# A change to a kernel

A Trainium2 kernel in raw Bass. Each change is traced through the code before it is run; then its result is given, and at the end why.

## The inputs

From the reference program:

~~~python
D_MODEL = 1024
BATCH = 1
SEQ = 512
DEPTH = 1
D_MIX = D_MODEL
D_A = D_MIX // 2
D_B = D_MIX - D_A
CHUNK = 128
H_A = 4
HD_A = D_A // H_A
H_B = 4
HD_B = D_B // H_B
CONV_W = 31
D_FF = 4 * D_MODEL
IN_COLS = 2 * D_A + 2 * D_B
EPS = 1e-6
HEAD_DIM = 64
DSA_HEADS = 8
DIFF_HEADS = 4
DIFF_DIM = 64
IDX_HEADS = 8
IDX_DIM = 64
TOPK_MAX = 256
D_FF_2 = 4 * D_MODEL
ROPE_THETA = 10000.0
Q_BLOCK = 128
NEG = -1e30
DSA_W = DSA_HEADS * HEAD_DIM
DIFF_W = DIFF_HEADS * 2 * DIFF_DIM
MIX_W = DSA_W + DIFF_W
IN_SIZES = (DSA_W, DSA_W, DSA_W,
            IDX_HEADS * IDX_DIM, IDX_DIM, IDX_HEADS,
            DIFF_W, DIFF_W, DIFF_W)
IN_COLS_2 = int(sum(IN_SIZES))
SPLIT_POINTS = tuple(int(v) for v in np.cumsum(IN_SIZES)[:-1])
f32 = jnp.float32
_drawn_inputs = setup_inputs
def setup_inputs(seed=0):
    out = dict(first_inputs(seed))
    for name, value in second_inputs(seed + 1).items():
        if name != "x":
            out[name + "_2"] = value
    return out
def setup_inputs(seed=0):
    import zlib
    import numpy as np
    out = dict(_drawn_inputs(seed))
    spreads = {}
    factors = {'sgu_ln_g': 9.54,
     'sgu_ln_b': 23.607,
     'conv_ln_b': 3.391,
     'g_post_mix_2': 3.989,
     'g_pre_mlp_2': 12.617,
     'g_post_mlp_2': 45.136,
     'g_diff_sub_2': 12.129,
     'lambda_q1_2': 43.528,
     'lambda_k1_2': 200.0,
     'lambda_q2_2': 2.781,
     'sgu_b': 3.059}
    for name, (base, spread) in spreads.items():
        noise = np.random.default_rng([zlib.crc32(name.encode()), seed]).standard_normal(out[name].shape)
        drawn = base * np.exp(spread * noise) if base else spread * noise
        out[name] = __import__('jax').numpy.asarray(drawn.astype(out[name].dtype))
    for name, factor in factors.items():
        out[name] = (out[name] * factor).astype(out[name].dtype)
    return out
~~~

## The kernel

This version passes the check below. Parts that the changes do not touch are left out, as marked.

~~~python
from contextlib import ExitStack
import math
import numpy as np
import concourse.bass as bass
from concourse import mybir
F32 = mybir.dt.float32
F32R = mybir.dt.float32r
ALU = mybir.AluOpType
ACT = mybir.ActivationFunctionType
P = 128
D = 1024
S = 512
KT = D // P
TB = S // P
FF = 4 * D
FT = FF // P
FH = FT // 2
TAPS = 31
PAD = TAPS - 1
POOL_TAPS = 10
HEADS = 8
HD = 64
# ... lines 23 to 25 left out
NEG = -1e30
TAKEN = -3e38
LAM_INIT = 0.8 - 0.6 * math.exp(0.0)
IDX_SCALE = (8 ** -0.5) * (64 ** -0.5)
# ... lines 30 to 35 stand in the diff
C_OUT1 = C_U + 4
C_FF1 = C_OUT1 + 8
C_IDXK = C_FF1 + 4 * FH
C_QI = C_IDXK + 1
# ... lines 40 to 43 left out
C_QK = C_VA + 4
C_OUT2 = C_QK + 8
C_FF2 = C_OUT2 + 8
CHUNKS = C_FF2 + 4 * FH
E_V, E_U, E_OUT1 = 8, 12, 16
E_FF1 = E_OUT1 + 16
E_P2 = E_FF1 + 2 * FH
# ... lines 51 to 56 left out
DIFF_TILES = DIFF_HEADS * TB
PAIRS = HEADS // 2
TILES = DIFF_TILES + PAIRS * TB
SPREAD_AT = {14: 0, 15: 1, 19: 2, 20: 3}
HIGH_AT = {16: 0, 17: 1, 19: 2, 20: 3}
# ... lines 62 to 67 stand in the diff
QK_EVICTED = (0, 0, 0, 1, 2, 3, 4, 6)
MOVES_AFTER = {C_QK + 10: 6, C_QK + 12: 7, C_QK + 13: 8, C_QK + 15: 9}
def part_at(n):
    if n < 10:
# ... lines 72 to 75 left out
def pieces_at(n):
    if n < min(PIECES):
        return range(0)
    first = sum(PIECES.get(m, 3) for m in range(min(PIECES), n))
    return range(first, first + PIECES.get(n, 3))
# ... lines 81 to 87 left out
def score_columns(n):
    tb = n % TB
    return slice(P, 3 * P) if tb == 1 else slice(0, (tb + 1) * P)
# ... lines 91 to 96 left out
for _name, _n in (("norm1", 8), ("norm2", 8), ("final", 8), ("pre_mix", 8), ("post_mix", 8),
                  ("pre_mlp", 8), ("conv_b", 4), ("conv_g", 4), ("conv_lb", 4),
                  ("diff_g", 1), ("sgu_g", 4), ("sgu_lb", 4), ("conv_w", 4 * TAPS)):
    COLS[_name] = _at
    _at += _n
# ... lines 102 to 107 stand in the diff
        place = [nc.sbuf_base + (-nc.sbuf_base) % 64]
        def size(shape):
            return 4 * int(np.prod(shape[1:]))
        def at(name, shape, dt, offset):
            return nc.alloc_sbuf_tensor_at(name, shape, dt, offset=offset)
        def sb(name, shape, dt=F32):
            offset = place[0]
            place[0] += size(shape) + (-size(shape)) % 32
            return at(name, shape, dt, offset)
        def sem(name):
            return ctx.enter_context(nc.semaphore(name))
        x = sb("x", [P, KT, S])
        xh_at = place[0]
        xh = sb("xh", [P, KT, S], F32R)
        xl_at = place[0]
# ... lines 123 to 128 stand in the diff
        ul_at = place[0]
        ul = sb("ul", [P, FH, S], F32R)
        ident = sb("ident", [P, P])
        ones = sb("ones", [P, P])
# ... lines 133 to 137 left out
        rb = sb("rb", [P, S])
        ss = sb("ss", [P, S])
        sq = [sb(f"sq{i}", [P, S]) for i in range(2)]
        sd = sb("sd", [P, 8])
        totals = sb("totals", [P, TB])
        row_squares = sb("row_squares", [P, 8])
        row_bias = sb("row_bias", [P, TB])
        row_factor = sb("row_factor", [P, 8])
# ... lines 146 to 152 stand in the diff
        mvs = sb("mvs", [P, TB, 8])
        stats = sb("stats", [P, TB, 8])
        max8 = sb("max8", [P, 3, 8])
        wnat = sb("wnat", [P, TB, 32])
# ... lines 157 to 160 left out
        nlam = sb("nlam", [P, 8])
        behind = place[0]
        half = FH // 2 * S * 4
        ug = at("ug", [P, 4, S], F32, uh_at + half)
# ... lines 165 to 170 left out
        rows = at("rows", [P, NROWS], F32, behind)
        mix_shift = at("mix_shift", [P, 4, P], F32, behind + 4 * NROWS)
        gpad = at("gpad", [P, 4, PAD + S], F32, behind + 7296)
        qi = at("qi", [P, 4, S], F32, uh_at)
        ka = at("ka", [P, 4, S], F32, uh_at)
        qd = at("qd", [P, 4, S], F32, uh_at + 8192)
        kd = at("kd", [P, 4, S], F32, uh_at + 16384)
        qa = at("qa", [P, 4, S], F32, uh_at + 24576)
        va = at("va", [P, TB, 512], F32, ul_at)
        vd = at("vd", [P, TB, 512], F32, ul_at + 8192)
        ropey = at("ropey", [P, 2, 2, S], F32, ul_at + 16384)
        probs4 = at("probs4", [P, 4, S], F32, ul_at + 24576)
        ym = at("ym", [P, KT, S], F32, uh_at + 8192)
        y0 = at("y0", [P, TB, 512], F32, behind)
        post = at("post", [P, D], F32, behind + 8192)
# ... lines 186 to 191 stand in the diff
        sinr = at("sinr", [P, S], F32, behind + 12288)
        probs5 = at("probs5", [P, S], F32, behind + 8192)
        probs6 = at("probs6", [P, S], F32, behind + 14336)
        probs = [probs4[:, i] for i in range(4)] + [probs5[:], probs6[:]]
        pT = [[tmp[3], vd[:, 0]], [tmb[2], vd[:, 1]]]
        turn_bank = [3, 0]
        relus = [sq[0], sq[1], tmb[2], tmp[3]]
        kept = [tmb[0], tmb[1], rb, vd[:, 2]]
        assert behind + 16384 <= nc.sbuf_usable_end, (behind + 16384, nc.sbuf_usable_end)
        bank = [ctx.enter_context(nc.psum_tensor(f"bank{i}", [P, S], F32)) for i in range(8)]
# ... lines 202 to 211 left out
        raw_loaded = [sem(f"raw_loaded{i}") for i in range(SLOTS)]
        high_ready, split_ready, chunk_done = sem("high_ready"), sem("split_ready"), sem("chunk_done")
# ... lines 214 to 216 left out
        sums_done, totals_ready, sd_ready, rn_ready, bc_done, bc_used = (
            sem("sums_done"), sem("totals_ready"), sem("sd_ready"), sem("rn_ready"), sem("bc_done"), sem("bc_used"))
        xh_ready, xl_ready, sq_ready, sq_added = sem("xh_ready"), sem("xl_ready"), sem("sq_ready"), sem("sq_added")
        xg_ready, x1_ready, part_done, conv_pool = sem("xg_ready"), sem("x1_ready"), sem("part_done"), sem("conv_pool")
        x1_kept, tap_ready, first_even_done = sem("x1_kept"), sem("tap_ready"), sem("first_even_done")
        evacuated, down_out = sem("evacuated"), sem("down_out")
        dve_chain = sem("dve_chain")
        sig_ready, glu_ready, conv_step = sem("sig_ready"), sem("glu_ready"), sem("conv_step")
        centered, cm_ready, head_sq, silu_ready = (
            sem("centered"), sem("cm_ready"), sem("head_sq"), sem("silu_ready"))
        u_ready, v_stats, v_std, v_factor, v_normed = (
            sem("u_ready"), sem("v_stats"), sem("v_std"), sem("v_factor"), sem("v_normed"))
        mix_sums, mix_shifts, mixed, mix_shifted, mix_used = (
            sem("mix_sums"), sem("mix_shifts"), sem("mixed"), sem("mix_shifted"), sem("mix_used"))
# ... lines 231 to 236 stand in the diff
        tables_scaled, rope_step, rope_ready = sem("tables_scaled"), sem("rope_step"), sem("rope_ready")
        rope_moved = [sem("rope_moved_even"), sem("rope_moved_odd")]
        ki_ready, ki_moved, wi_transposed, wnat_ready = (
            sem("ki_ready"), sem("ki_moved"), sem("wi_transposed"), sem("wnat_ready"))
        logit_done, relu_out, score_step, top_step = (
            sem("logit_done"), sem("relu_out"), sem("score_step"), sem("top_step"))
        scores_done, shifted, exp_done, probs_ready, turned, pT_ready, pv_done, o_kept = (
            sem("scores_done"), sem("shifted"), sem("exp_done"), sem("probs_ready"), sem("turned"),
            sem("pT_ready"), sem("pv_done"), sem("o_kept"))
        lam_exp, eps_scaled = sem("lam_exp"), sem("eps_scaled")
        ym_gained, y_scaled, x4_ready, x4_kept = (
            sem("ym_gained"), sem("y_scaled"), sem("x4_ready"), sem("x4_kept"))
        post_loaded, x4_turned, x4_moved, rows_done = (
            sem("post_loaded"), sem("x4_turned"), sem("x4_moved"), sem("rows_done"))
        first_squares, first_bias, first_gained, last_squares, last_root, last_factor, last_gained, first_scaled = (
# ... lines 252 to 257 stand in the diff
        @block.sync
        def _(sp):
            stream = a["wstream"]
            for k in range(KT):
                if k == 0:
                    sp.dma_start(raw[0][:, 0:512], stream[0][:, 0:512]).then_inc(half_loaded, 16)
                sp.dma_start(x[:, k], a["xT"][k]).then_inc(x_loaded[k], 16)
                if k == 3:
                    sp.dma_start(raw[0][:, 512:], stream[0][:, 512:]).then_inc(raw_loaded[0], 16)
                if k == 4:
                    sp.dma_start(raw[1][:], stream[1]).then_inc(raw_loaded[1], 16)
            for c in (2, 3):
                sp.dma_start(raw[c][:], stream[c]).then_inc(raw_loaded[c], 16)
            def load_rounds(first, last):
                with sp.Fori(first, last) as i:
                    for c in range(SLOTS):
                        sp.wait_ge(split_ready, i * SLOTS + (c - SLOTS + 1))
                        sp.dma_start(raw[c][:], stream[bass.ds(i * SLOTS + c, 1), :, :].rearrange("a p n -> (a p) n")
                                     ).then_inc(raw_loaded[c], 16)
            def load(n):
                sp.wait_ge(split_ready, n - SLOTS + 1)
                sp.dma_start(raw[n % SLOTS][:], stream[n]).then_inc(raw_loaded[n % SLOTS], 16)
            def move_rope(g, dst, m):
                sp.wait_ge(rope_ready, g + 1)
                if g == 7:
                    sp.wait_ge(logit_done, 24)
                for hh in range(4):
                    for part in range(2):
                        p0 = 64 * (hh % 2) + 32 * part
# ... lines 287 to 293 stand in the diff
                    g = MOVES_AFTER[n]
                    move_rope(g, (qa, ka)[g % 2], (g - 6) // 2)
            load_rounds(moving + 3, CHUNKS // SLOTS)
            for n in range(CHUNKS // SLOTS * SLOTS, CHUNKS):
                load(n)
            def store(t, d):
                ds = slice(512 * d, 512 * d + 512)
                sp.dma_start(a["out"][t][:, ds], x4rows[:, t, ds]).then_inc(stored, 16)
            for t in range(TB):
                sp.wait_ge(result, t + 1)
                store(t, 1)
                if t:
                    sp.wait_ge(pool_result, t)
# ... lines 307 to 311 left out
        def _(pool):
# ... lines 313 to 327 left out
            def high(c):
                nc.gpsimd.tensor_scalar(wh[c][:], raw[c][:], 1.0, 1.0, ALU.mult, ALU.mult).then_inc(high_ready, 1)
            def low(c):
                nc.gpsimd.tensor_tensor(wl[c][:], raw[c][:], wh[c][:].bitcast(F32), ALU.subtract
                                        ).then_inc(split_ready, 1)
# ... lines 333 to 354 left out
            def split_rounds(first, last):
                with pool.Fori(first, last) as i:
                    for c in range(SLOTS):
                        pool.wait_ge(raw_loaded[c], i * 16 + 16)
                        pool.wait_ge(chunk_done, i * SLOTS + (c - SLOTS + 1))
                        pool.sem_inc(slot_open, 1)
                        high(c)
                        pool.wait_ge(high_ready, i * SLOTS + (c + 1))
                        low(c)
# ... lines 364 to 382 left out
            def conv_taps(n):
                for t in range(pool_taps[0], pool_taps[0] + n):
                    src, w = gpad[:, 3, t:t + S], col("conv_w", 3 * TAPS + t)
# ... lines 386 to 396 left out
            def x4_squares():
# ... lines 398 to 400 left out
                for k in range(2, KT):
                    pool.wait_ge(sq_ready, done + k + 1)
                    pool.wait_ge(sq_added, done + k)
                    nc.gpsimd.tensor_tensor(ss[:], ss[:], sq[k % 2][:], ALU.add).then_inc(sq_added, 1)
# ... lines 405 to 408 left out
                           C_OUT1 + 3: (lambda: head_low(1), ),
                           C_OUT1 + 4: (lambda: conv_taps(POOL_TAPS - 8),),
                           C_OUT1 + 6: (lambda: head_low(2),)}
            for n in range(SLOTS, C_FF1):
# ... lines 413 to 420 stand in the diff
                    head_low2(0)
                    head_low2(1)
            split_rounds(last_round + 1, (C_FF2 + 3) // SLOTS)
            second_round = (C_FF2 + 3) // SLOTS
# ... lines 425 to 428 left out
            split_rounds(second_round + 1, CHUNKS // SLOTS)
# ... lines 430 to 436 left out
        def _(pe):
            mm = nc.tensor.matmul
            def three(out, wh_, wl_, mh, ml, start, stop):
                mm(out, wh_, mh, start=start, stop=False)
                mm(out, wh_, ml, start=False, stop=False)
                return mm(out, wl_, mh, start=False, stop=stop)
            def chunk_transposed(s, out, mh, ml, operand=None, tiles0=0, start=True, stop=True, hooks={},
                                 tokens=slice(0, S)):
                for k in range(8):
                    if operand is not None:
                        pe.wait_ge(operand[0], operand[1] + k + 1)
                    ks = slice(k * P, k * P + P)
                    last = three(out, wh[s][:, ks], wl[s][:, ks], mh[:, tiles0 + k, tokens], ml[:, tiles0 + k, tokens],
                                 start and k == 0, stop and k == 7)
                    if k in hooks:
                        hooks[k]()
                last.then_inc(chunk_done, 1)
# ... lines 454 to 473 left out
            def several(n0, banks, tiles0, between=None, evacuated_before=None, lag=0):
                for turn in range(8 + lag * (len(banks) - 1)):
                    for c, b in enumerate(banks):
# ... lines 477 to 480 left out
                        ks = slice(k * P, k * P + P)
# ... lines 482 to 516 left out
            def head_sums(h):
                at = 4 * (h % 2)
# ... lines 519 to 666 left out
            def feed_first(c0, e0, xl0, i, squares, together, between=None):
                several(c0, range(together), xl0, between, evacuated_before=e0 - 4)
                sums_at, spread_at = (0, 2) if i == 5 else (2, 4)
                norms = {sums_at: lambda: norm_sums(i, ss, 0, sq_added, squares),
                         spread_at: lambda: norm_spread(i)}
                for c in range(together, 4):
                    pe.wait_ge(split_ready, c0 + c + 1)
                    pe.wait_ge(evacuated, e0 + c - 3)
# ... lines 675 to 688 stand in the diff
                        pe.wait_ge(split_ready, dn0 + c + 1)
                        if kk == 0 and h:
                            pe.wait_ge(down_out, 8 * h + o - 1)
                        chunk_transposed((dn0 + c) % SLOTS, bank[4 + o][:], uh, ul, tiles0=8 * kk,
                                         operand=(ul_ready, ul0 + h * FH + 8 * kk) if o == 0 else None,
                                         start=kk == 0, stop=kk == 1)
                    with pe.Fori(1, 4) as r:
                        for c in range(4):
                            o, kk = divmod(c, 2)
                            pe.wait_ge(split_ready, r * 4 + (dn0 + c + 1))
                            if kk == 0:
                                pe.wait_ge(down_out, r * 2 + (8 * h + o - 1))
# ... lines 701 to 828 left out
            def project_part(c, k0, k1):
                out, slot = bank[QK_BANKS[c]], (C_QK + c) % SLOTS
# ... lines 831 to 833 left out
                for k in range(k0, k1):
                    ks = slice(k * P, k * P + P)
# ... lines 836 to 910 left out
            for h in range(2):
                up0 = C_FF2 + 2 * FH * h
# ... lines 913 to 924 left out
        def _(act):
# ... lines 926 to 1030 left out
            for k in range(KT):
                act.wait_ge(x1_ready, k + 1)
                A(xh[:, k], x1_bank[k % 4][:], ACT.Copy, scale=col("norm2", k)).then_inc(xh_ready, 1)
                A(x[:, k], x1_bank[k % 4][:], ACT.Copy).then_inc(x1_kept, 1)
                act.wait_ge(x1_kept, k + 1)
# ... lines 1036 to 1041 stand in the diff
                for h in range(2):
                    with act.Fori(0, FH // 4) as r:
                        for c in range(4):
                            act.wait_ge(evacuated, r * 4 + (e0 + h * FH + c + 1))
                            if u0 or h:
                                act.wait_ge(ul_ready, r * 4 + (u0 + h * FH + c - 3))
# ... lines 1048 to 1054 stand in the diff
                A(xh[:, k], x[:, k], ACT.Copy, scale=fgp[:, k:k + 1]).then_inc(xh_ready, 1)
                square(x[:, k])
                square(x[:, k], scale=col("final", k))
# ... lines 1058 to 1060 left out
            act.wait_ge(lam_dots, 2)
            A(nlam[:, 2:4], nlam[:, 0:2], ACT.Exp).then_inc(lam_exp, 1)
            act.wait_ge(tables_scaled, 2)
            norm_rb(6, rb)
            norm_rb(7, rb2)
            def move_rope(g, dst, m):
# ... lines 1067 to 1109 left out
            def exp(n):
                diff, h, tb = tile_of(n)
                N = (tb + 1) * P
                for e in range(2):
                    slot = 2 * (n % 3) + e
# ... lines 1115 to 1143 left out
            def step(n):
# ... lines 1145 to 1169 left out
                if n > DIFF_TILES + TB and n % TB == 1 or n == TILES:
                    pair = (n - DIFF_TILES - 1) // TB - (n != TILES)
# ... lines 1172 to 1230 left out
        def _(dve):
            V = nc.vector
            chain = [0]
            def link(ins):
                chain[0] += 1
                ins.then_inc(dve_chain, 1)
                dve.wait_ge(dve_chain, chain[0])
            def mul(out, p, q):
                return V.tensor_tensor(out, p, q, ALU.mult)
# ... lines 1240 to 1300 left out
            def conv(taps):
                for i in range(steps[0], steps[0] + taps):
                    j, t = DVE_TAPS[i]
                    first = t - (POOL_TAPS if j == 3 else 0)
# ... lines 1305 to 1308 left out
                    acc = conv_acc[i % 2][:]
                    src = gpad[:, j, t:t + S]
# ... lines 1311 to 1317 left out
                    else:
                        out = (conv_o if t % 2 else conv_a)[:, j % 2] if t >= TAPS - 2 else acc
                        ins = V.scalar_tensor_tensor(out=out, in0=src, scalar=w, in1=acc, op0=ALU.mult, op1=ALU.add)
# ... lines 1321 to 1497 left out
            def hidden(h, e0, u0, up0, b0=0):
                with dve.Fori(0, FH // 4) as r:
                    for c in range(4):
                        dve.wait_ge(chunk_done, r * 4 + (up0 + c + 1))
                        if u0 or h:
                            dve.wait_ge(uh_ready, r * 4 + (u0 + h * FH + c - 3))
                        V.scalar_tensor_tensor(out=tmp[c][:], in0=bank[b0 + c][:], scalar=0.0, in1=rb[:], op0=ALU.max,
                                               op1=ALU.mult).then_inc(evacuated, 1)
                        dve.wait_ge(uh_ready, r * 4 + (u0 + h * FH + c + 1))
# ... lines 1507 to 1530 stand in the diff
                    add_square(ss, True)
                    add_square(ss2, True)
# ... lines 1533 to 1542 stand in the diff
            link(mul(stats[:, 0, 0:4], rn[:, 0:4], NB[:, 4:8]))
            mul(rn[:, 4:8], stats[:, 0, 0:4], rn[:, 0:4]).then_inc(second_mean, 1)
            dve.wait_ge(sd_ready, 8)
            link(V.reciprocal(stats[:, 1, 0:4], sd[:, 4:8]))
            mul(rn1[:], stats[:, 1, 0:4], rn[:, 0:4]).then_inc(rn_ready, 2)
            dve.wait_ge(bc_done, 7)
            dve.wait_ge(tables_loaded, 32)
            mul(cosr[:], cosr[:], NB[:]).then_inc(tables_scaled, 1)
            mul(sinr[:], sinr[:], NB[:]).then_inc(tables_scaled, 1)
            dve.wait_ge(tables_scaled, 2)
            dve.wait_ge(lam_dots, 2)
            dve.wait_ge(chunk_done, C_IDXK + 1)
# ... lines 1555 to 1591 left out
            def index_scores(i0):
                for i in range(i0, i0 + 4):
# ... lines 1594 to 1600 left out
                    else:
                        dve.wait_ge(score_step, i)
                        ins = V.scalar_tensor_tensor(out=work[:, tb, 0:N], in0=relus[i % 4][:, 0:N], scalar=w,
# ... lines 1604 to 1652 left out
            def shift(n):
# ... lines 1654 to 1658 left out
                for e in range(2):
                    slot = 2 * (n % 3) + e
                    dve.wait_ge(scores_done, 2 * (n + (tb == 0)) + e + 1)
                    V.tensor_tensor_reduce(out=probs[slot][:, 0:N], in0=bank[4 + e][:, score_columns(n)], in1=m,
                                           scale=-ATT_SCALE, scalar=3e38, op0=ALU.add, op1=ALU.min,
                                           accum_out=soft[:, slot:slot + 1]).then_inc(shifted, 1)
            def normalise(n):
                diff, h, tb = tile_of(n)
                N = (tb + 1) * P
                slot = 2 * (n % 3)
# ... lines 1669 to 1689 left out
            def step(n):
# ... lines 1691 to 1718 left out
                if n > DIFF_TILES + TB and n % TB == 2:
                    pair = (n - DIFF_TILES) // TB - 1
# ... lines 1721 to 1818 left out
def kernel(**inputs):
# ... lines 1820 to 1825 left out
    def tiles(w, n):
# ... lines 1827 to 1843 left out
    at = np.cumsum([0, 512, 512, 512, 512, 64, 8, 512, 512, 512])
# ... lines 1845 to 1858 left out
    rows = [f["sgu_b"], f["lambda_q1_2"], f["lambda_k1_2"], f["lambda_q2_2"],
# ... lines 1860 to 1881 left out
~~~

## The check

Each version is built for the chip and then run in the instruction-level simulator with its race detector on. The run must end, and the outputs must be finite and agree with the reference within bounds. A version can fail by a data race, a semaphore race, a deadlock, NaN or inf, wrong values, a read of memory that it has not written, or a refusal by the build. The simulator fills memory that was never written with NaN and refuses most reads of bytes that still belong to an earlier tile.

## Change 1, to the kernel above

~~~diff
--- before.py
+++ after.py
@@ -30,6 +30,10 @@
 ATT_SCALE = 64 ** -0.5
 SLOTS = 4
 WARM_MIDDLE = 3
+Q = S // 2
+EARLY = slice(0, Q)
+LATE = slice(Q, S)
+PLAIN = 8
 C_GLU = 0
 C_V = C_GLU + 8
 C_U = C_V + 4
@@ -62,6 +66,7 @@
 LOW_AT = {20: 2, 21: 3}
 X3_FROM = 22
 PIECES = {20: 2, 21: 2, 24: 2, 27: 2, 30: 2, 31: 2, 32: 2}
+T_AFTER = (1, 2, 4, 5)
 OUT2_BANKS = (0, 6, 2, 3)
 X1_BANKS = (4, 5, 6, 3)
 QK_BANKS = (0, 1, 2, 0, 1, 2, 0, 2)
@@ -102,6 +107,18 @@
 NCOLS = _at
 ROW_BS, ROW_LAM = 0, S
 NROWS = S + 4 * HD
+def pair_runs():
+    return ((0, PLAIN), (FH // 2 - PLAIN // 2, 2 * FH))
+def pairs_of(h):
+    first, at = pair_runs()[h]
+    last = (FH // 2 - PLAIN // 2) if h == 0 else first + FH // 2
+    return range(first, last)
+def chunk_of(p):
+    first, at = pair_runs()[0 if p < FH // 2 - PLAIN // 2 else 1]
+    return C_FF1 + at + 2 * (p - first)
+def tile_pair(p):
+    f = chunk_of(p) - C_FF1
+    return f if f < FH else f - FH
 def build(nc, a):
     ctx = ExitStack()
     with ctx:
@@ -123,6 +140,7 @@
         xl = sb("xl", [P, KT, S], F32R)
         raw = [sb(f"raw{i}", [P, 1024]) for i in range(SLOTS)]
         wh = [sb(f"wh{i}", [P, 1024], F32R) for i in range(SLOTS)]
+        wl_at = place[0]
         wl = [sb(f"wl{i}", [P, 1024], F32R) for i in range(SLOTS)]
         uh_at = place[0]
         uh = sb("uh", [P, FH, S], F32R)
@@ -146,7 +164,9 @@
         rn = sb("rn", [P, 8])
         rn1 = sb("rn1", [P, TB])
         fgp = sb("fgp", [P, KT])
+        tmp_at = place[0]
         tmp = [sb(f"tmp{i}", [P, S]) for i in range(4)]
+        tmb_at = place[0]
         tmb = [sb(f"tmb{i}", [P, S]) for i in range(4)]
         ss2 = tmp[2]
         rb2 = ss
@@ -186,6 +206,13 @@
         x4b = at("x4b", [P, 4, TB, KT, 32], F32, xh_at)
         x4r = at("x4r", [P, TB, KT, 4, 32], F32, xl_at)
         x4rows = x4r[:].rearrange("p t k b j -> p t (k b j)")
+        pair_buffer3 = at("pair_buffer3", [P, S], F32, wl_at - 2048)
+        first_product = at("first_product", [P, Q], F32, wl_at + 3 * 4096 + 2048)
+        second_sum = at("second_sum", [P, Q], F32, wl_at + 3 * 4096 + 3072)
+        t_high = [at(f"t_high{i}", [P, 4, Q], F32R, o) for i, o in
+                  enumerate((behind, behind + 8192, tmb_at, tmp_at))]
+        t_low = [at(f"t_low{i}", [P, 4, Q], F32R, o + 4096) for i, o in
+                 enumerate((behind, behind + 8192, tmb_at, tmp_at))]
         work = at("work", [P, TB, S], F32, behind)
         ki = at("ki", [P, S], F32, behind + 8192)
         cosr = at("cosr", [P, S], F32, behind + 10240)
@@ -231,6 +258,11 @@
         mixa_high, mixa_low, mixb_high, mixb_low = (
             sem("mixa_high"), sem("mixa_low"), sem("mixb_high"), sem("mixb_low"))
         square_ready, uh_ready, ul_ready = sem("square_ready"), sem("uh_ready"), sem("ul_ready")
+        scaled_part, t_made, t_rounded, t_ready = (
+            sem("scaled_part"), sem("t_made"), sem("t_rounded"), sem("t_ready"))
+        sum_made, sum_rounded, sum_ready = sem("sum_made"), sem("sum_rounded"), sem("sum_ready")
+        product_done, product_kept, part_added = sem("product_done"), sem("product_kept"), sem("part_added")
+        raised = sem("raised")
         natural_done, even_out_done = sem("natural_done"), sem("even_out_done")
         gain_ready, second_mean, lam_dots, x3_ready = (
             sem("gain_ready"), sem("second_mean"), sem("lam_dots"), sem("x3_ready"))
@@ -252,6 +284,12 @@
             sem("first_squares"), sem("first_bias"), sem("first_gained"), sem("last_squares"), sem("last_root"),
             sem("last_factor"), sem("last_gained"), sem("first_scaled"))
         result, pool_result, stored = sem("result"), sem("pool_result"), sem("stored")
+        pair_buffers = [sq[0][:], sq[1][:], ss[:], pair_buffer3[:]]
+        def pair_buffer(p, i):
+            return pair_buffers[2 * (p % 2) + i]
+        def chunk_tile(p):
+            f = chunk_of(p) - C_FF1
+            return f if f < FH else f - FH
         def col(name, k, n=1):
             return cols[:, COLS[name] + k:COLS[name] + k + n]
         block = ctx.enter_context(nc.Block())
@@ -287,7 +325,14 @@
                         sp.dma_start(dst[p0:p0 + 32, 2 * m + hh // 2], ropey[32 * hh:32 * hh + 32, g % 2, part]
                                      ).then_inc(rope_moved[g % 2], 16)
             moving = (C_OUT2 - 1) // SLOTS
-            load_rounds(1, moving)
+            load_rounds(1, (C_FF1 + PLAIN + SLOTS) // SLOTS)
+            for h in range(2):
+                first, last = chunk_of(pairs_of(h)[0]), chunk_of(pairs_of(h)[-1]) + 2
+                for n in range(first + SLOTS, last + SLOTS):
+                    sp.wait_ge(sum_made, 4 * (pairs_of(h)[0] + (n - SLOTS - first) // 2 + 1))
+                    load(n)
+                following = C_FF1 + 2 * FH if h == 0 else moving * SLOTS
+                load_rounds((last + SLOTS) // SLOTS, (following + SLOTS) // SLOTS if h == 0 else moving)
             for n in range(moving * SLOTS, moving * SLOTS + 3 * SLOTS):
                 load(n)
                 if n in MOVES_AFTER:
@@ -413,8 +458,47 @@
                 split_chunk(n)
                 for job in after_chunk.get(n, ()):
                     job()
+            def split_pair(p):
+                n = chunk_of(p)
+                a, b = raw[n % SLOTS], raw[(n + 1) % SLOTS]
+                alone = p == pairs_of(0 if n < C_FF1 + FH else 1)[0]
+                pool.wait_ge(raw_loaded[n % SLOTS], 16 * (n // SLOTS + 1))
+                if alone:
+                    pool.wait_ge(chunk_done, n - 3)
+                else:
+                    pool.wait_ge(product_done, 6 * (p - 1) + 2)
+                nc.gpsimd.tensor_scalar(wh[0][:], a[:], 1.0, 1.0, ALU.mult, ALU.mult).then_inc(high_ready, 1)
+                pool.wait_ge(high_ready, n + 1)
+                nc.gpsimd.tensor_tensor(wl[0][:, 0:512], a[:, 0:512], wh[0][:, 0:512].bitcast(F32), ALU.subtract)
+                nc.gpsimd.tensor_tensor(wl[0][:, 512:], a[:, 512:], wh[0][:, 512:].bitcast(F32), ALU.subtract
+                                        ).then_inc(split_ready, 1)
+                pool.wait_ge(raw_loaded[(n + 1) % SLOTS], 16 * ((n + 1) // SLOTS + 1))
+                pool.wait_ge(chunk_done, n)
+                nc.gpsimd.tensor_scalar(wh[3][:, 0:512], b[:, 512:], 1.0, 1.0, ALU.mult, ALU.mult
+                                        ).then_inc(high_ready, 1)
+                pool.wait_ge(high_ready, n + 2)
+                nc.gpsimd.tensor_tensor(wl[3][:, 0:512], b[:, 512:], wh[3][:, 0:512].bitcast(F32), ALU.subtract
+                                        ).then_inc(split_ready, 1)
+            def split_behind(n0, p, tiles):
+                for c in range(SLOTS):
+                    n = n0 + c
+                    pool.wait_ge(raw_loaded[c], 16 * (n // SLOTS + 1))
+                    if c < 3:
+                        pool.wait_ge(product_done, 6 * p + 2 * c + 2)
+                    else:
+                        pool.wait_ge(chunk_done, n0)
+                        pool.wait_ge(ul_ready, tiles)
+                    high(c)
+                    pool.wait_ge(high_ready, n + 1)
+                    low(c)
             last_round = (C_OUT2 + 3) // SLOTS
-            split_rounds(C_FF1 // SLOTS, last_round)
+            split_rounds(C_FF1 // SLOTS, (C_FF1 + PLAIN) // SLOTS)
+            for h in range(2):
+                for p in pairs_of(h):
+                    split_pair(p)
+                n0 = C_FF1 + 2 * FH * h + FH
+                split_behind(n0, pairs_of(h)[-1], FH * (h + 1))
+                split_rounds(n0 // SLOTS + 1, n0 // SLOTS + FH // SLOTS if h == 0 else last_round)
             for n in range(last_round * SLOTS, last_round * SLOTS + SLOTS):
                 split_chunk(n)
                 if n == C_OUT2 + 3:
@@ -675,14 +759,59 @@
                     if c == 3 and i == 5:
                         pe.wait_ge(xl_ready, xl0 + KT)
                     chunk_transposed((c0 + c) % SLOTS, bank[c][:], xh, xl, hooks=norms if c == together else {})
+            def product(out, slot, part, mh, ml):
+                for k in range(4):
+                    ks = slice(512 * part + k * P, 512 * part + k * P + P)
+                    last = three(out, wh[slot][:, ks], wl[slot][:, ks], mh(k), ml(k), k == 0, k == 3)
+                return last
+            def pair(p, e, alone):
+                n = chunk_of(p)
+                out = [bank[(7 * (p - pairs_of(0 if n < C_FF1 + FH else 1)[0]) + i) % 5][:, EARLY] for i in range(7)]
+                pe.wait_ge(split_ready, n + 1)
+                if alone:
+                    pe.wait_ge(evacuated, e - 3)
+                else:
+                    pe.wait_ge(part_added, 5 * p - 3)
+                product(out[0], 0, 0, lambda k: xh[:, k, EARLY], lambda k: xl[:, k, EARLY]).then_inc(product_done, 1)
+                if alone:
+                    pe.wait_ge(evacuated, e - 2)
+                else:
+                    pe.wait_ge(part_added, 5 * p - 2)
+                product(out[1], 0, 1, lambda k: xh[:, 4 + k, EARLY], lambda k: xl[:, 4 + k, EARLY]
+                        ).then_inc(product_done, 1)
+                if p == 0:
+                    pe.wait_ge(t_ready, 16)
+                pe.wait_ge(sum_ready, 4 * p + 1)
+                if alone:
+                    pe.wait_ge(evacuated, e - 1)
+                else:
+                    pe.wait_ge(part_added, 5 * p)
+                product(out[2], 1, 1, lambda k: t_high[1][:, k], lambda k: t_low[1][:, k]).then_inc(product_done, 1)
+                pe.wait_ge(sum_ready, 4 * p + 2)
+                pe.wait_ge(evacuated, e if alone else e - 1)
+                product(out[3], 1, 0, lambda k: t_high[0][:, k], lambda k: t_low[0][:, k]).then_inc(product_done, 1)
+                pe.wait_ge(sum_ready, 4 * p + 3)
+                pe.wait_ge(evacuated, e)
+                if alone and p:
+                    pe.wait_ge(down_out, 8)
+                product(out[4], 2, 0, lambda k: t_high[2][:, k], lambda k: t_low[2][:, k]).then_inc(product_done, 1)
+                pe.wait_ge(sum_ready, 4 * p + 4)
+                pe.wait_ge(product_kept, p + 1)
+                product(out[5], 2, 1, lambda k: xh[:, 4 + k, LATE], lambda k: xl[:, 4 + k, LATE]
+                        ).then_inc(product_done, 1)
+                pe.wait_ge(split_ready, n + 2)
+                pe.wait_ge(part_added, 5 * p + 1)
+                product(out[6], 3, 0, lambda k: t_high[3][:, k], lambda k: t_low[3][:, k]).then_inc(chunk_done, 2)
             def feed_forward(c0, e0, ul0):
                 for h in range(2):
                     up0 = c0 + 2 * FH * h
-                    with pe.Fori(1 - h, FH // 4) as r:
-                        for c in range(4):
-                            pe.wait_ge(split_ready, r * 4 + (up0 + c + 1))
-                            pe.wait_ge(evacuated, r * 4 + (e0 + h * FH + c - 3))
-                            chunk_transposed((up0 + c) % SLOTS, bank[c][:], xh, xl)
+                    if h == 0:
+                        for c in range(4, PLAIN):
+                            pe.wait_ge(split_ready, up0 + c + 1)
+                            pe.wait_ge(evacuated, e0 + c - 3)
+                            chunk_transposed((up0 + c) % SLOTS, bank[c % 4][:], xh, xl)
+                    for p in pairs_of(h):
+                        pair(p, e0 + h * FH + tile_pair(p), p == pairs_of(h)[0])
                     dn0 = up0 + FH
                     for c in range(4):
                         o, kk = divmod(c, 2)
@@ -1036,6 +1165,74 @@
                 square(x[:, k])
             norm_sd(5)
             norm_rb(5, rb)
+            def squared(f, src, out, previous=None):
+                A(uh[:, f % FH], src, ACT.Square).then_inc(uh_ready, 1)
+                if previous is not None:
+                    act.wait_ge(ul_ready, previous)
+                A(out, src, ACT.Square).then_inc(square_ready, 1)
+            def scaled_parts(k):
+                act.wait_ge(t_ready, 4 * k)
+                A(bank[4][:, EARLY], x[:, k, EARLY], ACT.Copy, scale=col("norm2", k)).then_inc(scaled_part, 1)
+                A(bank[5][:, EARLY], x[:, 4 + k, LATE], ACT.Copy, scale=col("norm2", 4 + k)).then_inc(scaled_part, 1)
+            def t_round(k):
+                for i, (t, src) in enumerate(((0, bank[4][:, EARLY]), (2, bank[5][:, EARLY]),
+                                              (1, bank[4][:, LATE]), (3, bank[5][:, LATE]))):
+                    act.wait_ge(t_made, 4 * k + (2 if i < 2 else i + 1))
+                    A(t_high[t][:, k], src, ACT.Copy).then_inc(t_rounded, 1)
+            def sum_round(p, i):
+                n = chunk_of(p)
+                alone = p == pairs_of(0 if n < C_FF1 + FH else 1)[0]
+                slot, part, made = ((1, 1, 2), (1, 0, 1), (2, 0, 4), (2, 1, 3))[i]
+                act.wait_ge(sum_made, 4 * p + made)
+                if alone:
+                    act.wait_ge(chunk_done, n - 3 + slot)
+                else:
+                    act.wait_ge(product_done, 6 * (p - 1) + 3 + i)
+                A(wh[slot][:, 512 * part:512 * part + 512], bank[7 - made % 2][:], ACT.Copy).then_inc(sum_rounded, 1)
+            def keep_product(p):
+                first = pairs_of(0 if p < FH // 2 - PLAIN // 2 else 1)[0]
+                act.wait_ge(product_done, 6 * p + 1)
+                if p > first:
+                    act.wait_ge(part_added, 5 * p - 3)
+                A(first_product[:], bank[7 * (p - first) % 5][:, EARLY], ACT.Copy).then_inc(product_kept, 1)
+            def raise_tile(p, i):
+                f = chunk_tile(p) + i
+                act.wait_ge(evacuated, E_FF1 + f + 1)
+                A(pair_buffer(p, i), pair_buffer(p, i), ACT.Relu).then_inc(raised, 1)
+                act.wait_ge(raised, 2 * p + i + 1)
+                A(uh[:, f % FH], pair_buffer(p, i), ACT.Square).then_inc(uh_ready, 1)
+            def square_tile(p, i):
+                f = chunk_tile(p) + i
+                act.wait_ge(ul_ready, f)
+                A(bank[5][:], pair_buffer(p, i), ACT.Square).then_inc(square_ready, 1)
+            for c in range(PLAIN):
+                act.wait_ge(evacuated, E_FF1 + c + 1)
+                A(uh[:, c], sq[c % 2][:], ACT.Square).then_inc(uh_ready, 1)
+                A(sq[c % 2][:], sq[c % 2][:], ACT.Square).then_inc(square_ready, 1)
+                if c in T_AFTER:
+                    scaled_parts(T_AFTER.index(c))
+                    t_round(T_AFTER.index(c))
+                if c == PLAIN - 2:
+                    for i in range(4):
+                        sum_round(0, i)
+            for h in range(2):
+                run = pairs_of(h)
+                if h:
+                    for i in range(4):
+                        sum_round(run[0], i)
+                    act.wait_ge(down_out, 8)
+                for p in run:
+                    keep_product(p)
+                    if p > run[0]:
+                        square_tile(p - 1, 1)
+                    if p < run[-1]:
+                        for i in range(4):
+                            sum_round(p + 1, i)
+                    raise_tile(p, 0)
+                    square_tile(p, 0)
+                    raise_tile(p, 1)
+                square_tile(run[-1], 1)
+            act.wait_ge(chunk_done, C_FF1 + 3 * FH)
             act.dma_start(cosr[:], a["cos"]).then_inc(tables_loaded, 16)
             act.dma_start(sinr[:], a["sin"]).then_inc(tables_loaded, 16)
             def hidden(e0, u0):
@@ -1048,7 +1245,6 @@
                             A(tmb[c][:], tmp[c][:], ACT.Square).then_inc(square_ready, 1)
                             A(uh[:, bass.ds(r * 4 + c, 1), :].rearrange("p a n -> p (a n)"), tmp[c][:], ACT.Square
                               ).then_inc(uh_ready, 1)
-            hidden(E_FF1, 0)
             act.wait_ge(gain_ready, 1)
             for k in range(KT):
                 act.wait_ge(down_out, 8 + k + 1)
@@ -1507,24 +1703,156 @@
                         V.tensor_tensor(ul[:, bass.ds(r * 4 + c, 1), :].rearrange("p a n -> p (a n)"), tmb[c][:],
                                         uh[:, bass.ds(r * 4 + c, 1), :].rearrange("p a n -> p (a n)").bitcast(F32),
                                         ALU.subtract).then_inc(ul_ready, 1)
-            def down_loop(dn0, acc):
-                with dve.Fori(0, 4) as r:
-                    for o in range(2):
-                        dve.wait_ge(chunk_done, r * 4 + (dn0 + 2 * o + 2))
-                        dst = acc[:, bass.ds(r * 2 + o, 1), :].rearrange("p a n -> p (a n)")
-                        V.tensor_tensor(dst, bank[4 + o][:], dst, ALU.add).then_inc(down_out, 1)
-            def down_tile(k, dn0, acc, done0):
-                dve.wait_ge(chunk_done, dn0 + 2 * k + 2)
-                dve.wait_ge(down_out, done0)
-                V.tensor_tensor(acc[:, k], bank[4 + k % 2][:], acc[:, k], ALU.add).then_inc(down_out, 1)
-            hidden(0, E_FF1, 0, C_FF1)
-            down_loop(C_FF1 + FH, x)
-            hidden(1, E_FF1, 0, C_FF1 + 2 * FH)
+            def lam_products():
+                link(mul(tmp[0][:, 0:HD], rows[:, ROW_LAM:ROW_LAM + HD], rows[:, ROW_LAM + HD:ROW_LAM + 2 * HD]))
+                V.reduce_sum(nlam[:, 0:1], tmp[0][:, 0:HD], mybir.AxisListType.X).then_inc(lam_dots, 1)
+                link(mul(tmp[1][:, 0:HD], rows[:, ROW_LAM + 2 * HD:ROW_LAM + 3 * HD], rows[:, ROW_LAM + 3 * HD:]))
+                V.reduce_sum(nlam[:, 1:2], tmp[1][:, 0:HD], mybir.AxisListType.X).then_inc(lam_dots, 1)
+                dve.wait_ge(lam_dots, 2)
+            def t_sums(k):
+                first, second = x[:, k], x[:, 4 + k]
+                g1, g2 = col("norm2", k), col("norm2", 4 + k)
+                t1, t2, t3, t4 = bank[4][:, EARLY], bank[4][:, LATE], bank[5][:, EARLY], bank[5][:, LATE]
+                def scaled_less(out, src, gain, other):
+                    V.scalar_tensor_tensor(out=out, in0=src, scalar=gain, in1=other, op0=ALU.mult, op1=ALU.subtract
+                                           ).then_inc(t_made, 1)
+                def t_rest(t, src, rounded):
+                    dve.wait_ge(t_rounded, 4 * k + rounded)
+                    V.tensor_tensor(t_low[t][:, k], src, t_high[t][:, k].bitcast(F32), ALU.subtract
+                                    ).then_inc(t_ready, 1)
+                dve.wait_ge(scaled_part, 2 * k + 2)
+                scaled_less(t1, first[:, LATE], g1, t1)
+                scaled_less(t3, first[:, LATE], g1, t3)
+                dve.wait_ge(t_made, 4 * k + 2)
+                t_rest(0, t1, 1)
+                scaled_less(t2, second[:, LATE], g2, t1)
+                t_rest(2, t3, 2)
+                dve.wait_ge(t_made, 4 * k + 3)
+                t_rest(1, t2, 3)
+                scaled_less(t4, second[:, EARLY], g2, t2)
+                dve.wait_ge(t_made, 4 * k + 4)
+                t_rest(3, t4, 4)
+            def raws(p):
+                n = chunk_of(p)
+                return raw[n % SLOTS], raw[(n + 1) % SLOTS]
+            def weight_sums_first(p):
+                ra, rbw = raws(p)
+                n = chunk_of(p)
+                for m in (n, n + 1):
+                    dve.wait_ge(raw_loaded[m % SLOTS], 16 * (m // SLOTS + 1))
+                if p:
+                    dve.wait_ge(sum_ready, 4 * p)
+                V.tensor_tensor(bank[6][:], rbw[:, 0:512], rbw[:, 512:], ALU.add).then_inc(sum_made, 1)
+                dve.wait_ge(sum_made, 4 * p + 1)
+                V.tensor_tensor(bank[7][:], bank[6][:], ra[:, 0:512], ALU.subtract).then_inc(sum_made, 1)
+            def weight_sums_last(p):
+                ra, rbw = raws(p)
+                dve.wait_ge(sum_ready, 4 * p + 2)
+                V.tensor_tensor(bank[6][:], ra[:, 512:], bank[7][:], ALU.subtract).then_inc(sum_made, 1)
+                V.tensor_tensor(bank[7][:], bank[7][:], rbw[:, 512:], ALU.subtract).then_inc(sum_made, 1)
+            def weight_rest(p, i):
+                slot, part, made = ((1, 1, 2), (1, 0, 1), (2, 0, 4), (2, 1, 3))[i]
+                at = slice(512 * part, 512 * part + 512)
+                dve.wait_ge(sum_made, 4 * p + made)
+                dve.wait_ge(sum_rounded, 4 * p + i + 1)
+                V.tensor_tensor(wl[slot][:, at], bank[7 - made % 2][:], wh[slot][:, at].bitcast(F32), ALU.subtract
+                                ).then_inc(sum_ready, 1)
+            def product_bank(p, i):
+                first = pairs_of(0 if p < FH // 2 - PLAIN // 2 else 1)[0]
+                return bank[(7 * (p - first) + i) % 5][:, EARLY]
+            def first_corner(p):
+                dve.wait_ge(product_done, 6 * p + 2)
+                dve.wait_ge(product_kept, p + 1)
+                V.tensor_tensor(pair_buffer(p, 0)[:, EARLY], product_bank(p, 1), first_product[:], ALU.add
+                                ).then_inc(part_added, 1)
+            def second_product(p):
+                dve.wait_ge(product_done, 6 * p + 3)
+                V.tensor_tensor(second_sum[:], product_bank(p, 2), first_product[:], ALU.add).then_inc(part_added, 1)
+            def fifth_product(p):
+                dve.wait_ge(product_done, 6 * p + 4)
+                dve.wait_ge(part_added, 5 * p + 2)
+                V.tensor_tensor(pair_buffer(p, 0)[:, LATE], product_bank(p, 3), second_sum[:], ALU.add
+                                ).then_inc(part_added, 1)
+            def seventh_product(p):
+                dve.wait_ge(product_done, 6 * p + 5)
+                V.tensor_tensor(pair_buffer(p, 1)[:, EARLY], product_bank(p, 4), second_sum[:], ALU.add
+                                ).then_inc(part_added, 1)
+                dve.wait_ge(part_added, 5 * p + 3)
+                V.tensor_tensor(pair_buffer(p, 1)[:, LATE], product_bank(p, 4), pair_buffer(p, 0)[:, LATE], ALU.add
+                                ).then_inc(part_added, 1)
+            def third_product(p):
+                dve.wait_ge(product_done, 6 * p + 6)
+                dve.wait_ge(part_added, 5 * p + 5)
+                out = pair_buffer(p, 0)[:, LATE]
+                V.tensor_tensor(out, product_bank(p, 5), out, ALU.add).then_inc(evacuated, 1)
+            def fourth_product(p):
+                dve.wait_ge(chunk_done, chunk_of(p) + 2)
+                dve.wait_ge(part_added, 5 * p + 4)
+                out = pair_buffer(p, 1)[:, EARLY]
+                V.tensor_tensor(out, product_bank(p, 6), out, ALU.add).then_inc(evacuated, 1)
+            def rest_of_tile(f, src):
+                dve.wait_ge(square_ready, f + 1)
+                V.tensor_tensor(ul[:, f % FH], src, uh[:, f % FH].bitcast(F32), ALU.subtract).then_inc(ul_ready, 1)
+            def scaled_down(k, n0, done0):
+                dve.wait_ge(chunk_done, n0 + 2 * k + 2)
+                link(mul(bank[4 + k % 2][:], bank[4 + k % 2][:], rb[:]))
+                V.tensor_tensor(x[:, k], bank[4 + k % 2][:], x[:, k], ALU.add).then_inc(down_out, 1)
+            lam_products()
+            link(mul(rb[:], rb[:], rb[:]))
+            for c in range(PLAIN):
+                dve.wait_ge(chunk_done, C_FF1 + c + 1)
+                V.tensor_scalar(sq[c % 2][:], bank[c % 4][:], 0.0, None, ALU.max).then_inc(evacuated, 1)
+                rest_of_tile(c, sq[c % 2][:])
+                if c in T_AFTER:
+                    t_sums(T_AFTER.index(c))
+                if c == PLAIN - 2:
+                    weight_sums_first(0)
+                    weight_rest(0, 0)
+                    weight_rest(0, 1)
+                    weight_sums_last(0)
+                    weight_rest(0, 2)
+                    weight_rest(0, 3)
+            def pair_run(run):
+                for p in run:
+                    following = p < run[-1]
+                    first_corner(p)
+                    if following:
+                        weight_sums_first(p + 1)
+                    second_product(p)
+                    if p > run[0]:
+                        rest_of_tile(chunk_tile(p - 1) + 1, bank[5][:])
+                    fifth_product(p)
+                    if following:
+                        weight_rest(p + 1, 0)
+                        weight_rest(p + 1, 1)
+                    seventh_product(p)
+                    if following:
+                        weight_sums_last(p + 1)
+                    third_product(p)
+                    if following:
+                        weight_rest(p + 1, 2)
+                    fourth_product(p)
+                    if following:
+                        weight_rest(p + 1, 3)
+                    rest_of_tile(chunk_tile(p), bank[5][:])
+                rest_of_tile(chunk_tile(run[-1]) + 1, bank[5][:])
+            pair_run(pairs_of(0))
+            second = pairs_of(1)[0]
+            for k in range(KT):
+                scaled_down(k, C_FF1 + FH, 0)
+                if k == KT - 2:
+                    weight_sums_first(second)
+                    weight_rest(second, 0)
+                    weight_rest(second, 1)
+                    weight_sums_last(second)
+                    weight_rest(second, 2)
+                    weight_rest(second, 3)
+            pair_run(pairs_of(1))
             link(V.tensor_scalar(diff_gain[:], col("diff_g", 0), 1.0 - LAM_INIT, None, ALU.mult))
             mul(fgp[:], col("final", 0, 8), col("pre_mix", 0, 8)).then_inc(gain_ready, 1)
             dve.wait_ge(gain_ready, 1)
             for k in range(KT):
-                down_tile(k, C_FF1 + 3 * FH, x, 8)
+                scaled_down(k, C_FF1 + 3 * FH, 8)
                 low_part(k, x[:, k], fgp[:, k:k + 1])
                 if k == 0:
                     dve.wait_ge(uh_ready, 2 * FH)
@@ -1533,10 +1861,6 @@
                 else:
                     add_square(ss, False)
                     add_square(ss2, False)
-            link(mul(tmp[0][:, 0:HD], rows[:, ROW_LAM:ROW_LAM + HD], rows[:, ROW_LAM + HD:ROW_LAM + 2 * HD]))
-            V.reduce_sum(nlam[:, 0:1], tmp[0][:, 0:HD], mybir.AxisListType.X).then_inc(lam_dots, 1)
-            link(mul(tmp[1][:, 0:HD], rows[:, ROW_LAM + 2 * HD:ROW_LAM + 3 * HD], rows[:, ROW_LAM + 3 * HD:]))
-            V.reduce_sum(nlam[:, 1:2], tmp[1][:, 0:HD], mybir.AxisListType.X).then_inc(lam_dots, 1)
             dve.wait_ge(sd_ready, 7)
             dve.wait_ge(bc_done, 6)
             link(V.reciprocal(rn[:, 0:4], sd[:, 0:4]))
~~~

### Trace

1. Diff in order.
   - Constants Q, EARLY, LATE, PLAIN=8, T_AFTER, and helpers mapping pairs to chunks.
   - New aliases: `pair_buffer3` (upper half of wh[3]), `first_product` and `second_sum` (upper half of wl[3]), and `t_high`/`t_low` over `behind`, tmb and tmp.
   - New semaphores.
   - SP loads raw by pair.
   - Pool gains `split_pair` and `split_behind`.
   - PE replaces the up-projection Fori by `pair` on banks 0-4.
   - ACT gains rounding, raising and squaring; the cos/sin DMAs move later.
   - DVE gains sums and products, squares rb, scales after the down projection, and moves the lambda products earlier.

2. Indices. C_FF1=24, FH=16, E_FF1=32. `pairs_of(0)` is 0..3 with chunks 32..38; `pairs_of(1)` is 4..11 with chunks 56..70. Tiles are 8..14 and 16..30. Down chunks are 40..55 and 72..87. `evacuated` gains 8 in the plain part and 2 per pair: 48 after p=3, 64 after p=11, which meets E_P2.

3. Aliases. `t_high[0]` starts at `behind`, over `rows` (3072 bytes). Does it kill the lambda rows? `lam_products()` precedes `t_sums` on DVE and ends with `dve.wait_ge(lam_dots, 2)`; ACT's first `t_round` needs `t_made`, so it comes later. cosr at behind+10240 lies in `t_high[1]`; the ACT DMA waits for chunk_done 72, past the last pair. Closed. wh[3]'s lower 512 columns are all `split_pair` writes, so `pair_buffer3` is free; `split_behind` c=3 waits `ul_ready` 16 or 32 before rewriting the whole slot.

4. SP and Pool. Load n=40 waits sum_made 4*(0+(40-4-32)//2+1)=12, and inside `load` split_ready 37, so both readers of chunk 36 are done. First rounds are 1..8 (to chunk 35), pairs 36..43, rounds 11..14 (44..59), pairs 60..75. Pool: chunks 24..31, pairs, 40..43, rounds 11..13, then the same from 72. Counts of high_ready and split_ready stay one per chunk. `split_rounds` also does `pool.sem_inc(slot_open, 1)`, absent in the new functions; any waiters would stand on left-out lines, so nothing is concluded.

5. Operand slots. `split_pair(1)` rewrites slot 0 after product_done 2, both products that read it. `sum_round(1,0)` waits product_done 3, i=1 waits 4, i=2 waits 5, i=3 waits 6: exactly the readers of slots 1 and 2. Alone, n=56: chunk_done 54 and 55 free slots 1 and 2, and chunk_done 56 frees slot 3. Closed.

6. DVE legality. Each two-input instruction has at most one PSUM tensor: bank6 minus raw, bank7 minus wh, t1 with x, product bank with an SBUF buffer. The PSUM page of the Trainium skill allows this and no more. Writes to PSUM are 4-byte.

7. Banks 6 and 7. ACT reads bank 7 (made 2) and then bank 6; DVE's `weight_rest(p,0)` reads bank 7 after that rounding. `weight_sums_last` rewrites both only after sum_ready 4p+2, and ACT waits for made 4 before reading again. No two engines meet. Banks 4 and 5 in `t_sums`: t2 is written to bank 4 after t_rounded 1, t4 to bank 5 after t_rounded 3. PE reaches bank 4 for p=0 after t_ready 16.

8. Pair banks, i mapped by (7(p-first)+i)%5. In p=1: out[0] takes bank 2, wait part_added 2 (`second_product`); out[1] bank 3, wait 3; out[2] bank 4, wait 5 (both `seventh_product` reads); out[3] bank 0, evacuated e-1; out[4] bank 1, evacuated e. Within a pair, out[5] waits `product_kept` and out[6] waits part_added 5p+1. Every reuse inside a run is guarded.

9. Buffers and progress. `first_corner(2)` rewrites sq[0] after `rest_of_tile` of both tiles of pair 0. `third_product` waits part_added 5p+5, so ACT's raise sees both halves. `square_tile` waits ul_ready f before bank 5. ACT's h=1 squares wait down_out 8, so bank 5 is free of the first down pass. In a middle pair DVE's `weight_rest(p+1,0)` needs ACT's round, which needs product_done 6p+3 and sum_made 4p+6, made by DVE's earlier `weight_sums_first(p+1)`; no cycle appears.

10. The run's end: who frees bank 4 before the down projection takes it? Down c=0 writes `bank[4 + o][:]` with o=0. For h=0 the last pair is p=3, 7*3=21, and i=3 gives 24%5=4, so `fifth_product(3)` reads bank 4. PE after out[3] waits evacuated 46 (pair 2), sum_ready 15 and 16 (made by DVE in pair 2's iteration), product_kept 4, split_ready 40 and part_added 16 (`first_corner(3)`). `fifth_product(3)` is part_added 18.

11. Then down c=0 waits split_ready 41 and, per k, ul_ready 1..8. The plain tiles already gave 8. The down_out wait applies only with `h`. Pool's split of chunk 40 waits product_done 20 and raw_loaded, whose load waits sum_made 12 and split_ready 37. None follows `fifth_product(3)`. Its read and PE's start matmul into bank 4 are unordered.

12. Same question for h=1: p=11, 7*7=49, i=0 and i=5 fall on bank 4 (54%5=4). `third_product(11)` reads it after product_done 72. PE then does out[6], waiting part_added 56, and down c=0 with split_ready 73, down_out 7 and ul_ready 17..24 (pairs 4..7). `third_product(11)` signals evacuated 63, which PE does not wait for there. Again nothing orders them. Bank 5 is different: o=1 comes after c=1, whose waits reach ul_ready 16 or 32, after all pair reads.

13. In time, DVE would usually finish during the remaining products, so values may well be right; the order is still by duration only. The PSUM page of the Trainium skill makes a PE write beside a DVE read in one bank a collision, and asks for a semaphore guard by bank. The old up loop used only banks 0-3, so this handover is new.

14. Weighing: the unguarded handover of bank 4 from the last pair to the first down chunk is present on every schedule as a missing order, in both halves. The `slot_open` count remains undecided on hidden lines. The forecast is a data race on bank 4.

Verdict before the run: it fails with a data race (chance of passing: 24 in 100).

### Result

The version failed with a data race.

~~~text
PsumBankConflict: PSUM bank conflict (core 0): PE WRITE(bank4) and the earlier DVE READ(bank4) both use PSUM bank 4, partitions 0-31, and nothing orders them: the earlier instruction is DVE instruction #339 and engine PE is only synchronized with DVE instructions through #336.
Prior Instruction I-9131 : DVE TensorTensor wait:S[part_added]>=17 out=[dt.float32@ss_74_set+256:[[512, 128], [1, 256]]] in=[dt.float32@bank4_set:[[512, 128], [1, 256]], dt.float32@second_sum_128_set:[[256, 128], [1, 256]]] op=AluOpType.add  update:S[part_added]++1
Current Instruction I-2717 :  PE Matmult wait:S[ul_ready]>=1 out=[dt.float32@bank4_set:[[512, 128], [1, 512]]] in=[dt.float32r@uh_64_set:[[8192, 128], [1, 512]], dt.float32r@wh0_56_set:[[1024, 128], [1, 128]]] start_tensor_calc=True stop_tensor_calc=False tile_size=(128, 128) tile_position=(0, 0) 
~~~

## Trying a fix

Step 10 found this fault, and step 12 its twin in the second half. DVE instruction #339, waiting part_added 17, is `fifth_product(3)`; PE's matmul waiting ul_ready 1 opens the down projection in bank 4, synchronized only through #336. A repair must supply both handovers.

~~~diff
--- before.py
+++ after.py
@@ -813,4 +813,5 @@
                     for p in pairs_of(h):
                         pair(p, e0 + h * FH + tile_pair(p), p == pairs_of(h)[0])
+                    pe.wait_ge(evacuated, e0 + h * FH + FH - 1)
                     dn0 = up0 + FH
                     for c in range(4):
~~~

The new wait asks for evacuated 47 and then 63, the increments of `third_product(3)` and `third_product(11)`. The first follows `fifth_product(3)` on DVE through part_added 20; the second is itself the last bank 4 read. Both need only products that PE has already issued, so no cycle arises. Banks 0 to 3 and 5 are covered by ul_ready 16 and 32. Hidden risks are the `slot_open` count and later uses on left-out lines. Chance of passing: 73 in 100.

The patched version deadlocked.

~~~text
DeadlockException: Deadlock detected!
simulate(): machine quiescent with 44 timeline(s) still parked — deadlock:
  core 0 I-280: parked on SemWait { wait: SyncWait { sync_type: semaphore, id: 175, ant_name: Some("sum_made"), wait_mode: sem_ge_imm, wait_value: Some(24), wait_reg: None }, receive_overhead_ns: 0 }
  core 0 I-2957: parked on DeviceAcquire { device: Engine { engine: PE, component: WAIT_STAGE }, role: OTHER, parts: DeviceParts { mask: 65535, mode: 0 } }
  core 0 I-2957: parked on SemWait { wait: SyncWait { sync_type: semaphore, id: 144, ant_name: Some("evacuated"), wait_mode: sem_ge_imm, wait_value: Some(61), wait_reg: None }, receive_overhead_ns: 29 }
  core 0 I-2958: parked on DeviceAcquire { device: Engine { engine: PE, component: WAIT_STAGE }, role: OTHER, parts: DeviceParts { mask: 65535, mode: 0 } }
[cut]
~~~

### A second try, on top of the first

The race on bank 4 is gone; a second fault, which it hid, now shows. PE is parked on evacuated 61, SP (likely I-280) on sum_made 24; the message is cut after I-2958. For `pair(4)`, `chunk_of` gives 56, and `tile_pair` returns 32 - FH = 16, already counted over both halves. The change's call `e0 + h * FH + tile_pair(p)` adds FH again: e = 64, so `pe.wait_ge(evacuated, e - 3)` asks for 61. Only 48 evacuations exist before this pair. `first_corner(4)` then never gets product_done 26, the sums of pair 5 are not made, and SP's load of chunk 62 stays parked on 24. A repair has to supply e = 48. Dropping the doubled term at the call does so for every pair of the second half; `chunk_tile` is used without such a term.

~~~diff
--- before.py
+++ after.py
@@ -812,5 +812,5 @@
                             chunk_transposed((up0 + c) % SLOTS, bank[c % 4][:], xh, xl)
                     for p in pairs_of(h):
-                        pair(p, e0 + h * FH + tile_pair(p), p == pairs_of(h)[0])
+                        pair(p, e0 + tile_pair(p), p == pairs_of(h)[0])
                     pe.wait_ge(evacuated, e0 + h * FH + FH - 1)
                     dn0 = up0 + FH
~~~

In the first half e stays 40 to 46. In the second it is 48 to 62, so `pair(4)` asks for 45 to 48, all reached, and `pair(5)` for 49 and 50, the marks of `third_product(4)` and `fourth_product(4)`. From `pair(5)` on the bank guards thus name the right reads. The second half now runs for the first time; a third fault may show there, in the table loads or on left-out lines around `slot_open`, or in the numeric bounds. Chance of passing: 74 in 100.

The patched version passed the check.

The pass confirms both cures together: the handovers of bank 4 and e = 48 at the second half's start. It shows nothing of a chip, on which the patched version was not run. For h=0 the patch orders more than needed: 47 waits for `third_product(3)`, though `part_added` 18 would free bank 4, so the first down chunk also waits for `seventh_product(3)` and `third_product(3)`, which do not read bank 4. No part of the change is given up.

## Why change 1 failed

The deciding rule is in the PSUM page of the Trainium skill: PE writing a bank quadrant while VectorE reads it is a collision, which raises an error and mostly gives the reader wrong data, so a semaphore must order the two on that bank and quadrant; here both cover all four quadrants. A chip is exposed whenever DVE lags; overlap was not run. Before the change the up projection stayed in banks 0 to 3, so no up product was read from the bank where the down projection starts.

The second fault has another rule: a wait for at least a count can pass only if increments up to that count do not themselves depend on what the waiter does after that wait. The replaced loop waited for `r * 4 + (e0 + h * FH + c - 3)`, where r and c count within one half, so `h * FH` belonged there. `tile_pair` already numbers the tiles over both halves. A chip would stand still at that wait just as the simulator does, whatever the timing.

The trace in hindsight. The verdict was right. Steps 10 and 11 decided it: they name the bank, the missing count and the reader that the run reported.

Step 9 is false in "no cycle appears": with the doubled `h * FH` the first pair of the second half waits for evacuations that come only after its own products. The first try showed this as a deadlock. Step 12 is false in "PE then does out[6]": in the failing version PE never gets past p=4, so that race, though its arithmetic holds, is not reached, and step 14's "in both halves" falls with it. It would have been met once the deadlock was mended.

The pass of the patched version also settles, for the checker, the `slot_open` doubt that step 4 left to hidden lines.

To carry over. When products rotate over PSUM banks by a modulus, compute the bank of the last products of each run and find the wait that frees it before the next phase writes there; also evaluate every wait threshold with the second half's actual arguments.
